# A change to a kernel

A Trainium2 kernel in Tile for eight cores. Each change is traced through the code before it is run; then its result is given, and at the end why.

## The inputs

From the reference program:

~~~python
D_MODEL = 1024
BATCH = 1
SEQ = 1024
DEPTH = 1
HEAD_DIM = 64
SWA_Q_HEADS = 8
SWA_KV_HEADS = 2
SWA_GROUP = SWA_Q_HEADS // SWA_KV_HEADS
WINDOW = 128
SWA_BLOCK = 128
DIFF_HEADS = 4
DIFF_QBLOCK = 128
ROPE_THETA = 10000.0
N_EXPERTS = 32
TOP_K = 4
D_FF = D_MODEL
SWIGLU_LIMIT = 7.0
SWIGLU_ALPHA = 1.702
MOE_BLOCK = 128
RMS_EPS = 1e-5
SWA_Q_W = SWA_Q_HEADS * HEAD_DIM
SWA_KV_W = SWA_KV_HEADS * HEAD_DIM
DIFF_QK_W = DIFF_HEADS * 2 * HEAD_DIM
DIFF_V_W = DIFF_HEADS * 2 * HEAD_DIM
IN_SPLITS = (SWA_Q_W, SWA_KV_W, SWA_KV_W, DIFF_QK_W, DIFF_QK_W, DIFF_V_W, D_MODEL, D_MODEL)
IN_WIDTH = sum(IN_SPLITS)
kernel_name = "hybrid_swa_sink_diffattn_gated_moe"
_drawn_inputs = setup_float32
def setup_float32(seed: int = 0) -> dict:
    key = jax.random.key(0)
    ks = jax.random.split(key, 22)
    n = lambda k, shape, s: jax.random.normal(k, shape, jnp.float32) * s
    L, D, E, F = DEPTH, D_MODEL, N_EXPERTS, D_FF
    return {
        "x": n(ks[0], (BATCH, SEQ, D), 1.0),
        "attn_norm_g": 1.0 + n(ks[1], (L, D), 0.01),
        "w_in": n(ks[2], (L, D, IN_WIDTH), D ** -0.5),
        "b_in": n(ks[3], (L, IN_WIDTH), 0.02),
        "swa_sinks": n(ks[4], (L, SWA_Q_HEADS), 0.5),
        "diff_lambda_q1": n(ks[5], (L, HEAD_DIM), 0.1),
        "diff_lambda_k1": n(ks[6], (L, HEAD_DIM), 0.1),
        "diff_lambda_q2": n(ks[7], (L, HEAD_DIM), 0.1),
        "diff_lambda_k2": n(ks[8], (L, HEAD_DIM), 0.1),
        "diff_subln_g": 1.0 + n(ks[9], (L, 2 * HEAD_DIM), 0.01),
        "w_swa_out": n(ks[10], (L, SWA_Q_W, D), SWA_Q_W ** -0.5),
        "w_diff_out": n(ks[11], (L, DIFF_V_W, D), DIFF_V_W ** -0.5),
        "w_o": n(ks[12], (L, D, D), D ** -0.5),
        "ffn_norm_g": 1.0 + n(ks[13], (L, D), 0.01),
        "router_w": n(ks[14], (L, D, E), D ** -0.5),
        "router_b": n(ks[15], (L, E), 0.01),
        "w1": n(ks[16], (L, E, D, 2 * F), D ** -0.5),
        "b1": n(ks[17], (L, E, 2 * F), 0.01),
        "w2": n(ks[18], (L, E, F, D), F ** -0.5),
        "b2": n(ks[19], (L, E, D), 0.01),
        "final_norm_g": 1.0 + n(ks[20], (D,), 0.01),
    }
def setup_float32(seed=0):
    import zlib
    import numpy as np
    out = dict(_drawn_inputs(seed))
    spreads = {}
    factors = {'swa_sinks': 7.391,
     'diff_lambda_q1': 29.08,
     'diff_subln_g': 7.894,
     'b1': 8.0,
     'b2': 46.537,
     'final_norm_g': 200.0,
     'ffn_norm_g': 2.922,
     'router_b': 8.872}
    for name, (base, spread) in spreads.items():
        noise = np.random.default_rng([zlib.crc32(name.encode()), seed]).standard_normal(out[name].shape)
        drawn = base * np.exp(spread * noise) if base else spread * noise
        out[name] = __import__('jax').numpy.asarray(drawn.astype(out[name].dtype))
    for name, factor in factors.items():
        out[name] = (out[name] * factor).astype(out[name].dtype)
    return out
def setup_inputs():
    return {k: jnp.asarray(v).astype(jnp.bfloat16) for k, v in setup_float32(0).items()}
~~~

## The kernel

This version passes the check below.

~~~python
import math
import ml_dtypes
import numpy as np
import concourse.bass as bass
from concourse import mybir
F32 = mybir.dt.float32
BF16 = mybir.dt.bfloat16
FP16 = mybir.dt.float16
U32 = mybir.dt.uint32
I32 = mybir.dt.int32
ACT = mybir.ActivationFunctionType
ALU = mybir.AluOpType
AX = mybir.AxisListType
SEQ = 1024
D = 1024
NT = 8
EPS = 1e-5
NE = 8
NEG = -1.0e30
GROUPS = [list(range(8))]
def input_shard_spec():
    ax = ("core_a", "core_b", "hbm")
    return {
        "w1": (None, ax[:2], None, None),
        "b1": (None, ax[:2], None),
        "w2": (None, ax[:2], ax[2], None),
    }
def _tables():
    pos = np.arange(SEQ, dtype=np.float32)
    inv = 10000.0 ** (-np.arange(0, 64, 2, dtype=np.float32) / 64)
    ang = pos[:, None] * inv[None, :].astype(np.float32)
    c, s = np.cos(ang).T, np.sin(ang).T
    c64 = np.concatenate([c, c], 0)
    s64 = np.concatenate([-s, s], 0)
    tab = np.stack([np.concatenate([c64, c64], 0), np.concatenate([s64, s64], 0)], 1)
    return tab.astype(np.float16)
def _bf_consts():
    i = np.arange(128)
    ident = np.eye(128)
    perm = np.zeros((128, 128))
    for m in range(128):
        g, r = divmod(m, 64)
        perm[g * 64 + (r + 32) % 64, m] = 1.0
    mprev = np.where(i[None, :] > i[:, None], 0.0, NEG)
    mcur = np.where(i[None, :] <= i[:, None], 0.0, NEG)
    tri = (i[:, None] < i[None, :]).astype(np.float64)
    ones = np.ones((128, 128))
    iota = np.broadcast_to(np.arange(128)[None, :], (128, 128))
    return np.concatenate([ident, perm, mprev, mcur, tri, ones, iota], 1).astype(ml_dtypes.bfloat16)
def _f_consts():
    p = np.arange(128)[:, None]
    thr = np.broadcast_to(np.array([128.0 * j for j in range(NT)] + [1e9])[None, :], (128, NT + 1))
    tokid = np.arange(NT)[None, :] * 128 + p
    return np.concatenate([thr, tokid, p, SEQ + p, -(SEQ + p)], 1).astype(np.float32)
def kernel(tc, ins, outs):
    nc = tc.nc
    out = outs[0]
    pid = nc.partition_id()
    x_d = ins["x"][0]
    w_in = ins["w_in"][0]
    b_in = ins["b_in"]
    tab_d = nc.inline_tensor(_tables(), name="rope_tab")
    cst_d = nc.inline_tensor(_bf_consts(), name="bf_consts")
    tok_d = nc.inline_tensor(_f_consts(), name="f_consts")
    hdram = nc.dram_tensor("h_all", [SEQ, D], BF16)
    hmine = nc.dram_tensor("h_mine", [128, D], BF16)
    ydram = nc.dram_tensor("y_part", [SEQ + 128, D], BF16)
    from contextlib import ExitStack
    with ExitStack() as stk:
        cp = stk.enter_context(tc.sbuf_pool(name="consts", bufs=1))
        wp = stk.enter_context(tc.sbuf_pool(name="wexp", bufs=1))
        ps = stk.enter_context(tc.psum_pool(name="ps", bufs=2))
        def psA():
            return ps.tile([128, 1024], F32, name="psA", tag="A")
        def psB():
            return ps.tile([128, 1024], BF16, name="psB", tag="B")
        def psC(shape):
            return ps.tile(shape, F32, name="psC", tag="C")
        cst = cp.tile([128, 7 * 128], BF16, name="cst")
        nc.scalar.dma_start(out=cst[:], in_=cst_d[:, :])
        ident = cst[:, 0:128]
        perm = cst[:, 128:256]
        mpc = cst[:, 256:512]
        mcur = cst[:, 384:512]
        tri = cst[:, 512:640]
        ones = cst[:, 640:768]
        iota = cst[:, 768:896]
        fc = cp.tile([128, 2 * NT + 4], F32, name="fc")
        nc.scalar.dma_start(out=fc[:], in_=tok_d[:, :])
        thr = fc[:, 0 : NT + 1]
        tokid = fc[:, NT + 1 : 2 * NT + 1]
        prow = fc[:, 2 * NT + 1 : 2 * NT + 2]
        dum = fc[:, 2 * NT + 2 : 2 * NT + 3]
        ndum = fc[:, 2 * NT + 3 : 2 * NT + 4]
        mhalf = cp.tile([128, 8], F32, name="mhalf")
        nc.vector.memset(mhalf[:], -0.5)
        x2 = cp.tile([128, D], F32, name="x2")
        gall = cp.tile([128, NT, 32], F32, name="gall")
        def rstd_of(pool, ssq, n, width, name):
            v = pool.tile([128, width], F32, name=name + "v")
            nc.vector.tensor_scalar(v[:], ssq, 1.0 / n, EPS, op0=ALU.mult, op1=ALU.add)
            r = pool.tile([128, width], F32, name=name + "r")
            nc.gpsimd.tensor_tensor(r[:], v[:], mhalf[:, 0:width], op=ALU.pow)
            return r
        half = pid % 2
        w1t, w2t = [None] * NE, [None] * NE
        def load_expert(pool, e):
            w1t[e] = pool.tile([128, 8, 1024], BF16, name=f"w1_{e}", tag=f"w1_{e % 6}")
            w2t[e] = pool.tile([128, 4, 1024], BF16, name=f"w2_{e}", tag=f"w2_{e % 6}")
            for i in range(2):
                nc.sync.dma_start(
                    out=w1t[e][:, :, i * 512 : (i + 1) * 512],
                    in_=ins["w1"][0, e][:, bass.ds(i * 1024 + half * 512, 512)].rearrange("(k p) c -> p k c", p=128),
                )
            nc.sync.dma_start(out=w2t[e][:], in_=ins["w2"][0, e].rearrange("(k p) c -> p k c", p=128))
        b1f = cp.tile([128, 8, NE], F32, name="b1f")
        with ExitStack() as fstk:
            fp = fstk.enter_context(tc.sbuf_pool(name="front", bufs=1))
            astk = fstk.enter_context(ExitStack())
            ap = astk.enter_context(tc.sbuf_pool(name="attn", bufs=1))
            wk = astk.enter_context(tc.sbuf_pool(name="work", bufs=2))
            gat = ap.tile([128, D], BF16, name="gat")
            nc.scalar.dma_start(out=gat[:], in_=ins["attn_norm_g"][0].partition_broadcast(128))
            wq = ap.tile([128, 8, 128], BF16, name="wq")
            wkk = ap.tile([128, 8, 128], BF16, name="wkk")
            wv = ap.tile([128, 8, 192], BF16, name="wv")
            def wcols(off, n):
                return w_in[:, bass.ds(off, n)].rearrange("(k p) c -> p k c", p=128)
            xs = []
            for t in range(NT):
                xt = wk.tile([128, D], BF16, name="xt", tag="xt", bufs=4)
                nc.sync.dma_start(out=xt[:], in_=x_d[t * 128 : (t + 1) * 128, :])
                xs.append(xt)
            nc.sync.dma_start(out=wq[:, :, 0:64], in_=wcols(768 + pid * 64, 64))
            nc.sync.dma_start(out=wq[:, :, 64:128], in_=wcols(pid * 64, 64))
            nc.sync.dma_start(out=wkk[:, :, 0:64], in_=wcols(1280 + pid * 64, 64))
            nc.sync.dma_start(out=wkk[:, :, 64:128], in_=wcols(512 + (pid // 4) * 64, 64))
            nc.sync.dma_start(out=wv[:, :, 0:128], in_=wcols(1792 + (pid // 2) * 128, 128))
            nc.sync.dma_start(out=wv[:, :, 128:192], in_=wcols(640 + (pid // 4) * 64, 64))
            bqk = fp.tile([128, 2], BF16, name="bqk")
            bcol = b_in.rearrange("a b -> b a")
            with nc.allow_non_contiguous_dma(reason="tiny bias columns"):
                nc.scalar.dma_start(out=bqk[0:64, 0:1], in_=bcol[bass.ds(768 + pid * 64, 64), :])
                nc.scalar.dma_start(out=bqk[64:128, 0:1], in_=bcol[bass.ds(pid * 64, 64), :])
                nc.scalar.dma_start(out=bqk[0:64, 1:2], in_=bcol[bass.ds(1280 + pid * 64, 64), :])
                nc.scalar.dma_start(out=bqk[64:128, 1:2], in_=bcol[bass.ds(512 + (pid // 4) * 64, 64), :])
            bqf = fp.tile([128, 2], F32, name="bqf")
            nc.vector.tensor_scalar(bqf[:, 0:1], bqk[:, 0:1], 0.125, None, op0=ALU.mult)
            nc.vector.tensor_copy(bqf[:, 1:2], bqk[:, 1:2])
            bv = fp.tile([128, 192], BF16, name="bv")
            nc.scalar.dma_start(out=bv[:, 0:128], in_=b_in[0, bass.ds(1792 + (pid // 2) * 128, 128)].partition_broadcast(128))
            nc.scalar.dma_start(out=bv[:, 128:192], in_=b_in[0, bass.ds(640 + (pid // 4) * 64, 64)].partition_broadcast(128))
            tab = ap.tile([128, 2, SEQ], FP16, name="tab")
            nc.scalar.dma_start(out=tab[:], in_=tab_d[:, :, :])
            sink = fp.tile([128, 1], BF16, name="sink")
            nc.scalar.dma_start(out=sink[:], in_=ins["swa_sinks"][0, bass.ds(pid, 1)].partition_broadcast(128))
            sinkf = fp.tile([128, 1], F32, name="sinkf")
            nc.vector.tensor_copy(sinkf[:], sink[:])
            lamv = fp.tile([128, 4, 64], BF16, name="lamv")
            for i, k in enumerate(("diff_lambda_q1", "diff_lambda_q2", "diff_lambda_k1", "diff_lambda_k2")):
                nc.scalar.dma_start(out=lamv[:, i, :], in_=ins[k][0].partition_broadcast(128))
            xl = fp.tile([128, D], BF16, name="xl")
            nc.scalar.dma_start(out=xl[:], in_=x_d[bass.ds(pid * 128, 128), :])
            wg = []
            for i in range(2):
                w = fp.tile([128, 8, D], BF16, name=f"wg{i}", tag="W16", bufs=2)
                nc.sync.dma_start(out=w[:], in_=w_in[:, 2304 + i * D : 2304 + (i + 1) * D].rearrange("(k p) c -> p k c", p=128))
                wg.append(w)
            bg = fp.tile([128, 2048], BF16, name="bg")
            nc.scalar.dma_start(out=bg[:], in_=b_in[0, 2304:4352].partition_broadcast(128))
            gsub = fp.tile([128, 128], BF16, name="gsub")
            nc.scalar.dma_start(out=gsub[:], in_=ins["diff_subln_g"][0].partition_broadcast(128))
            gff = fp.tile([128, D], BF16, name="gff")
            nc.scalar.dma_start(out=gff[:], in_=ins["ffn_norm_g"][0].partition_broadcast(128))
            rwb = fp.tile([128, 8, 32], BF16, name="rwb")
            nc.scalar.dma_start(out=rwb[:], in_=ins["router_w"][0].rearrange("(k p) c -> p k c", p=128))
            rb = fp.tile([128, 32], BF16, name="rb")
            nc.scalar.dma_start(out=rb[:], in_=ins["router_b"][0].partition_broadcast(128))
            b1r = fp.tile([NE, 1024], BF16, name="b1r")
            for i in range(2):
                nc.scalar.dma_start(out=b1r[:, i * 512 : (i + 1) * 512], in_=ins["b1"][0][:, bass.ds(i * 1024 + half * 512, 512)])
            tpb = psB()
            for j in range(8):
                nc.tensor.transpose(tpb[:, j * NE : (j + 1) * NE], b1r[:, j * 128 : (j + 1) * 128], ident[0:NE, 0:NE])
            nc.vector.tensor_copy(b1f[:].rearrange("p j e -> p (j e)"), tpb[:, 0 : 8 * NE])
            nc.vector.tensor_scalar(b1f[:, 4:8, :], b1f[:, 4:8, :], 1.0, None, op0=ALU.add)
            zt = fp.tile([128, D], BF16, name="zt")
            nc.gpsimd.memset(zt[:], 0.0)
            for t in range(9):
                nc.gpsimd.dma_start(out=ydram[t * 128 : (t + 1) * 128, :], in_=zt[:])
            for e in range(3):
                load_expert(wp, e)
            lp = fp.tile([128, 2, 64], F32, name="lp")
            nc.vector.tensor_tensor(lp[:], lamv[:, 0:2, :], lamv[:, 2:4, :], op=ALU.mult)
            ls = fp.tile([128, 2], F32, name="ls")
            nc.vector.tensor_reduce(ls[:], lp[:], axis=AX.X, op=ALU.add)
            le = fp.tile([128, 2], F32, name="le")
            nc.scalar.activation(le[:], ls[:], ACT.Exp)
            lam_init = 0.8 - 0.6 * math.exp(0.0)
            nlam = fp.tile([128, 1], F32, name="nlam")
            nc.vector.tensor_tensor(nlam[:], le[:, 1:2], le[:, 0:1], op=ALU.subtract)
            nc.vector.tensor_scalar(nlam[:], nlam[:], -lam_init, None, op0=ALU.add)
            hT = ap.tile([128, 8, SEQ], BF16, name="hT")
            for t in range(NT):
                sq = wk.tile([128, D], BF16, name="sq", tag="sq", bufs=1)
                ss = wk.tile([128, 1], F32, name="ss", tag="ss")
                nc.scalar.activation(sq[:], xs[t][:], ACT.Square, accum_out=ss[:])
                r = rstd_of(wk, ss[:], D, 1, "n1")
                xn = wk.tile([128, D], BF16, name="xn", tag="xn")
                nc.vector.scalar_tensor_tensor(xn[:], xs[t][:], r[:, 0:1], gat[:], op0=ALU.mult, op1=ALU.mult)
                tp = psB()
                for k in range(8):
                    nc.tensor.transpose(tp[:, k * 128 : (k + 1) * 128], xn[:, k * 128 : (k + 1) * 128], ident)
                nc.any.tensor_copy(hT[:, :, t * 128 : (t + 1) * 128], tp[:].rearrange("p (k c) -> p k c", k=8))
            V = ap.tile([128, NT, 192], BF16, name="V")
            for t in range(NT):
                pv = psC([128, 192])
                for k in range(8):
                    nc.tensor.matmul(pv[:], lhsT=hT[:, k, t * 128 : (t + 1) * 128], rhs=wv[:, k, :], start=(k == 0), stop=(k == 7))
                nc.vector.tensor_tensor(V[:, t, :], pv[:], bv[:], op=ALU.add)
            qk = []
            for i, w in enumerate((wq, wkk)):
                pa = psA()
                for h in range(2):
                    for k in range(8):
                        nc.tensor.matmul(pa[:, h * 512 : (h + 1) * 512], lhsT=w[:, k, :], rhs=hT[:, k, h * 512 : (h + 1) * 512], start=(k == 0), stop=(k == 7))
                q0 = ap.tile([128, SEQ], BF16, name=f"q0_{i}", tag="q0")
                nc.scalar.activation(q0[:], pa[:], ACT.Identity, bias=bqf[:, i : i + 1], scale=(0.125 if i == 0 else 1.0))
                pr = psA()
                for h in range(2):
                    nc.tensor.matmul(pr[:, h * 512 : (h + 1) * 512], lhsT=perm, rhs=q0[:, h * 512 : (h + 1) * 512], start=True, stop=True)
                qr = ap.tile([128, SEQ], BF16, name=f"qr_{i}")
                for h in range(2):
                    hs = slice(h * 512, (h + 1) * 512)
                    ta = wk.tile([128, 512], F32, name="ta", tag="ta", bufs=1)
                    nc.vector.tensor_tensor(ta[:], q0[:, hs], tab[:, 0, hs], op=ALU.mult)
                    tb = wk.tile([128, 512], F32, name="tb", tag="tb", bufs=1)
                    nc.vector.tensor_tensor(tb[:], pr[:, hs], tab[:, 1, hs], op=ALU.mult)
                    nc.vector.tensor_tensor(qr[:, hs], ta[:], tb[:], op=ALU.add)
                qk.append(qr)
            qT, kT = qk
            hl = fp.tile([128, 8, 128], BF16, name="hl")
            nc.vector.tensor_copy(hl[:], hT[:, :, bass.ds(pid * 128, 128)])
            sg = fp.tile([128, 2048], BF16, name="sg")
            for i in range(2):
                pg = psA()
                for h in range(2):
                    for k in range(8):
                        nc.tensor.matmul(pg[:, h * 512 : (h + 1) * 512], lhsT=hl[:, k, :], rhs=wg[i][:, k, h * 512 : (h + 1) * 512], start=(k == 0), stop=(k == 7))
                for h in range(2):
                    gt = wk.tile([128, 512], F32, name="gt", tag="ta", bufs=1)
                    o = i * 1024 + h * 512
                    nc.vector.tensor_tensor(gt[:], pg[:, h * 512 : (h + 1) * 512], bg[:, o : o + 512], op=ALU.add)
                    nc.scalar.activation(sg[:, o : o + 512], gt[:], ACT.Sigmoid)
            wo = fp.tile([128, 8, D], BF16, name="wo", tag="W16", bufs=2)
            nc.sync.dma_start(out=wo[:], in_=ins["w_o"][0].rearrange("(k p) c -> p k c", p=128))
            wsd = fp.tile([128, 8, D], BF16, name="wsd", tag="W16", bufs=2)
            nc.sync.dma_start(out=wsd[:, 0:4, :], in_=ins["w_swa_out"][0].rearrange("(k p) c -> p k c", p=128))
            nc.sync.dma_start(out=wsd[:, 4:8, :], in_=ins["w_diff_out"][0].rearrange("(k p) c -> p k c", p=128))
            snd = fp.tile([128, NT, 192], BF16, name="snd")
            rcv = fp.tile([128, NT, 192], BF16, name="rcv")
            for n in range(NT):
                kn = (n + 1) * 128
                S = psA()
                for c0 in range(0, kn, 512):
                    c1 = min(kn, c0 + 512)
                    last = c1 == kn
                    nc.tensor.matmul(S[:, c0:c1], lhsT=qT[0:64, n * 128 : (n + 1) * 128], rhs=kT[0:64, c0:c1], start=True, stop=not last)
                    if last:
                        nc.tensor.matmul(S[:, kn - 128 : kn], lhsT=ident, rhs=mcur, start=False, stop=True)
                nm = wk.tile([128, 1], F32, name="nm", tag="nm")
                nc.vector.tensor_reduce(nm[:], S[:, 0:kn], axis=AX.X, op=ALU.max, negate=True)
                P = wk.tile([128, SEQ], BF16, name="P", tag="P")
                rs = wk.tile([128, 1], F32, name="rs", tag="rs")
                nc.scalar.activation(P[:, 0:kn], S[:, 0:kn], ACT.Exp, bias=nm[:, 0:1], accum_out=rs[:])
                ri = wk.tile([128, 1], F32, name="ri", tag="ri")
                nc.vector.reciprocal(ri[:], rs[:])
                tp = psB()
                for j in range(n + 1):
                    nc.tensor.transpose(tp[:, j * 128 : (j + 1) * 128], P[:, j * 128 : (j + 1) * 128], ident)
                PT = wk.tile([128, SEQ], BF16, name="PT", tag="PT")
                nc.any.tensor_copy(PT[:, 0:kn], tp[:, 0:kn])
                po = psC([128, 128])
                for j in range(n + 1):
                    nc.tensor.matmul(po[:], lhsT=PT[:, j * 128 : (j + 1) * 128], rhs=V[:, j, 0:128], start=(j == 0), stop=(j == n))
                nc.vector.tensor_scalar(snd[:, n, 0:128], po[:], ri[:, 0:1], None, op0=ALU.mult)
                k0 = 128 if n == 0 else 0
                S2 = psC([128, 256])
                nc.tensor.matmul(S2[:, k0:256], lhsT=qT[64:128, n * 128 : (n + 1) * 128], rhs=kT[64:128, n * 128 - 128 + k0 : n * 128 + 128], start=True, stop=False)
                nc.tensor.matmul(S2[:, k0:256], lhsT=ident, rhs=mpc[:, k0:256], start=False, stop=True)
                m2 = wk.tile([128, 1], F32, name="m2", tag="m2")
                nc.vector.tensor_reduce(m2[:], S2[:, k0:256], axis=AX.X, op=ALU.max)
                nm2 = wk.tile([128, 1], F32, name="nm2", tag="nm2")
                nc.vector.tensor_scalar(nm2[:], m2[:], sinkf[:, 0:1], -1.0, op0=ALU.max, op1=ALU.mult)
                P2 = wk.tile([128, 256], BF16, name="P2", tag="P2")
                rs2 = wk.tile([128, 1], F32, name="rs2", tag="rs2")
                nc.scalar.activation(P2[:, k0:256], S2[:, k0:256], ACT.Exp, bias=nm2[:, 0:1], accum_out=rs2[:])
                es = wk.tile([128, 1], F32, name="es", tag="es")
                nc.scalar.activation(es[:], sinkf[:], ACT.Exp, bias=nm2[:, 0:1])
                ri2 = wk.tile([128, 1], F32, name="ri2", tag="ri2")
                nc.vector.tensor_tensor(ri2[:], rs2[:], es[:], op=ALU.add)
                nc.vector.reciprocal(ri2[:], ri2[:])
                tp2 = psB()
                for j in range(k0 // 128, 2):
                    nc.tensor.transpose(tp2[:, j * 128 : (j + 1) * 128], P2[:, j * 128 : (j + 1) * 128], ident)
                PT2 = wk.tile([128, 256], BF16, name="PT2", tag="PT2")
                nc.any.tensor_copy(PT2[:, k0:256], tp2[:, k0:256])
                po2 = psC([128, 64])
                for j in range(k0 // 128, 2):
                    nc.tensor.matmul(po2[:], lhsT=PT2[:, j * 128 : (j + 1) * 128], rhs=V[:, n - 1 + j, 128:192], start=(j == k0 // 128), stop=(j == 1))
                nc.vector.tensor_scalar(snd[:, n, 128:192], po2[:], ri2[:, 0:1], None, op0=ALU.mult)
            with tc.collective(replica_groups=GROUPS, shared_outs=[rcv[:]], sems=1) as cc:
                (rs_,) = cc.sems
                inc = cc.remote_dma_broadcast_einops(rcv[:], snd[:], remote_sem=rs_, rearrange="R P S F -> S P R F")
                cc.wait_inc(rs_, inc, acquire=[rcv[:]])
            astk.close()
            mp = fstk.enter_context(tc.sbuf_pool(name="mixp", bufs=1))
            rd = rcv[:].rearrange("p (h c) f -> p h c f", c=2)
            ob = mp.tile([128, 4, 128], F32, name="ob")
            nc.vector.scalar_tensor_tensor(ob[:], rd[:, :, 1, 0:128], nlam[:, 0:1], rd[:, :, 0, 0:128], op0=ALU.mult, op1=ALU.add)
            obq = mp.tile([128, 4, 128], F32, name="obq")
            nc.vector.tensor_tensor(obq[:], ob[:], ob[:], op=ALU.mult)
            oss = mp.tile([128, 4], F32, name="oss")
            nc.vector.tensor_reduce(oss[:], obq[:], axis=AX.X, op=ALU.add)
            orr = rstd_of(mp, oss[:], 128, 4, "on")
            obn = mp.tile([128, 4, 128], BF16, name="obn")
            gs8 = mp.tile([128, 128], F32, name="gs8")
            nc.vector.tensor_scalar(gs8[:], gsub[:], 1.0 - lam_init, None, op0=ALU.mult)
            for h in range(4):
                nc.vector.scalar_tensor_tensor(obn[:, h, :], ob[:, h, :], orr[:, h : h + 1], gs8[:], op0=ALU.mult, op1=ALU.mult)
            osw = mp.tile([128, 512], BF16, name="osw")
            nc.vector.tensor_copy(osw[:].rearrange("p (r f) -> p r f", r=8), rcv[:, :, 128:192])
            tp = psB()
            for j in range(4):
                nc.tensor.transpose(tp[:, j * 128 : (j + 1) * 128], osw[:, j * 128 : (j + 1) * 128], ident)
                nc.tensor.transpose(tp[:, 512 + j * 128 : 512 + (j + 1) * 128], obn[:, j, :], ident)
            oT = mp.tile([128, 1024], BF16, name="oT")
            nc.vector.tensor_copy(oT[:], tp[:])
            mix = mp.tile([128, 1024], F32, name="mix")
            pya = psA()
            for h in range(2):
                for k in range(4):
                    nc.tensor.matmul(pya[:, h * 512 : (h + 1) * 512], lhsT=oT[:, k * 128 : (k + 1) * 128], rhs=wsd[:, k, h * 512 : (h + 1) * 512], start=(k == 0), stop=(k == 3))
            nc.vector.tensor_tensor(mix[:], pya[:], sg[:, 0:1024], op=ALU.mult)
            pyb = psA()
            for h in range(2):
                for k in range(4):
                    nc.tensor.matmul(pyb[:, h * 512 : (h + 1) * 512], lhsT=oT[:, 512 + k * 128 : 512 + (k + 1) * 128], rhs=wsd[:, 4 + k, h * 512 : (h + 1) * 512], start=(k == 0), stop=(k == 3))
            mxb = mp.tile([128, 1024], F32, name="mxb")
            nc.vector.tensor_tensor(mxb[:], pyb[:], sg[:, 1024:2048], op=ALU.mult)
            mixb = mp.tile([128, 1024], BF16, name="mixb")
            nc.vector.tensor_tensor(mixb[:], mix[:], mxb[:], op=ALU.add)
            tp = psB()
            for k in range(8):
                nc.tensor.transpose(tp[:, k * 128 : (k + 1) * 128], mixb[:, k * 128 : (k + 1) * 128], ident)
            mT = mp.tile([128, 1024], BF16, name="mT")
            nc.vector.tensor_copy(mT[:], tp[:])
            po = psA()
            for h in range(2):
                for k in range(8):
                    nc.tensor.matmul(po[:, h * 512 : (h + 1) * 512], lhsT=mT[:, k * 128 : (k + 1) * 128], rhs=wo[:, k, h * 512 : (h + 1) * 512], start=(k == 0), stop=(k == 7))
            nc.vector.tensor_tensor(x2[:], po[:], xl[:], op=ALU.add)
            sq = mp.tile([128, D], BF16, name="sq", tag="sq")
            ss2 = mp.tile([128, 1], F32, name="ss2")
            nc.scalar.activation(sq[:], x2[:], ACT.Square, accum_out=ss2[:])
            r2 = rstd_of(mp, ss2[:], D, 1, "n2")
            h2f = mp.tile([128, D], F32, name="h2f")
            nc.vector.scalar_tensor_tensor(h2f[:], x2[:], r2[:, 0:1], gff[:], op0=ALU.mult, op1=ALU.mult)
            h2b = mp.tile([128, D], BF16, name="h2b")
            nc.vector.tensor_copy(h2b[:], h2f[:])
            nc.sync.dma_start(out=hmine[:, :], in_=h2b[:])
            identf = mp.tile([128, 128], F32, name="identf")
            nc.vector.tensor_copy(identf[:], ident)
            ptf = psA()
            for k in range(8):
                nc.tensor.transpose(ptf[:, k * 128 : (k + 1) * 128], h2f[:, k * 128 : (k + 1) * 128], identf[:])
            h2T = mp.tile([128, D], F32, name="h2T")
            nc.vector.tensor_copy(h2T[:], ptf[:])
            rwf = mp.tile([128, 8, 32], F32, name="rwf")
            nc.vector.tensor_copy(rwf[:], rwb[:])
            pl = psC([128, 32])
            for k in range(8):
                nc.tensor.matmul(pl[:], lhsT=h2T[:, k * 128 : (k + 1) * 128], rhs=rwf[:, k, :], start=(k == 0), stop=(k == 7))
            lg = mp.tile([128, 32], F32, name="lg")
            nc.vector.tensor_tensor(lg[:], pl[:], rb[:], op=ALU.add)
            t8 = mp.tile([128, 8], F32, name="t8")
            nc.vector.max(t8[:], lg[:])
            nmx = mp.tile([128, 1], F32, name="nmx")
            nc.vector.tensor_scalar(nmx[:], t8[:, 0:1], -1.0, None, op0=ALU.mult)
            ex = mp.tile([128, 32], F32, name="ex")
            nc.scalar.activation(ex[:], lg[:], ACT.Exp, bias=nmx[:, 0:1])
            em = mp.tile([128, 32], F32, name="em")
            es4 = mp.tile([128, 1], F32, name="es4")
            nc.vector.scalar_tensor_tensor(em[:], lg[:], t8[:, 3:4], ex[:], op0=ALU.is_ge, op1=ALU.mult, accum_out=es4[:])
            re4 = mp.tile([128, 1], F32, name="re4")
            nc.vector.reciprocal(re4[:], es4[:])
            G = mp.tile([128, 32], F32, name="G")
            nc.vector.tensor_scalar(G[:], em[:], re4[:, 0:1], None, op0=ALU.mult)
            with tc.collective(replica_groups=GROUPS, shared_outs=[gall[:], hdram[:, :]], sems=2) as cc:
                sa, sb = cc.sems
                ia = cc.remote_dma_broadcast_einops(gall[:], G[:], remote_sem=sa, repeat="R p f -> S p R f")
                ib = cc.remote_dma_broadcast_einops(hdram[:, :].flatten(), hmine[:, :].flatten(), remote_sem=sb, repeat="R c -> S (R c)")
                cc.wait_inc(sa, ia, acquire=[gall[:]])
                cc.wait_inc(sb, ib, acquire=[hdram[:, :]])
            b2s = mp.tile([32, D], BF16, name="b2s")
            nc.scalar.dma_start(out=b2s[:], in_=ins["b2"][0])
            Gb = mp.tile([128, 32], BF16, name="Gb")
            nc.vector.tensor_copy(Gb[:], G[:])
            tpg = psB()
            nc.tensor.transpose(tpg[0:32, 0:128], Gb[:], ident)
            GT = mp.tile([32, 128], BF16, name="GT")
            nc.vector.tensor_copy(GT[:], tpg[0:32, 0:128])
            pb = psA()
            for h in range(2):
                nc.tensor.matmul(pb[:, h * 512 : (h + 1) * 512], lhsT=GT[:], rhs=b2s[:, h * 512 : (h + 1) * 512], start=True, stop=True)
            nc.vector.tensor_tensor(x2[:], x2[:], pb[:], op=ALU.add)
        wp2 = stk.enter_context(tc.sbuf_pool(name="wexp2", bufs=1, reuse_waits="tile"))
        for e in range(3, 6):
            load_expert(wp2, e)
        dp = stk.enter_context(tc.sbuf_pool(name="disp", bufs=1))
        mstk = stk.enter_context(ExitStack())
        mk = mstk.enter_context(tc.sbuf_pool(name="moe", bufs=2))
        g4 = dp.tile([128, NT, NE], F32, name="g4")
        nc.vector.tensor_copy(g4[:], gall[:, :, bass.ds((pid // 2) * NE, NE)])
        mb = dp.tile([128, NT, NE], BF16, name="mb")
        nc.vector.tensor_scalar(mb[:], g4[:], 0.0, None, op0=ALU.is_gt)
        pp = psC([128, NT, NE])
        nc.tensor.matmul(pp[:], lhsT=tri, rhs=mb[:], start=True, stop=False)
        for kt in range(NT - 1):
            n = NT - 1 - kt
            nc.tensor.matmul(pp[:, kt + 1 :, :], lhsT=ones, rhs=mb[:, kt : kt + 1, :].to_broadcast([128, n, NE]), start=False, stop=(kt == NT - 2))
        pc = psC([128, NE])
        for kt in range(NT):
            nc.tensor.matmul(pc[:], lhsT=ones, rhs=mb[:, kt, :], start=(kt == 0), stop=(kt == NT - 1))
        cnt = dp.tile([128, NE], F32, name="cnt")
        nc.vector.tensor_copy(cnt[:], pc[:])
        jb = dp.tile([128, NE, NT], F32, name="jb")
        nc.vector.tensor_tensor(jb[:], cnt[:].unsqueeze(2).to_broadcast([128, NE, NT]), thr[:, 0:NT].unsqueeze(1).to_broadcast([128, NE, NT]), op=ALU.is_gt)
        nbf = dp.tile([128, NE], F32, name="nbf")
        nc.vector.tensor_reduce(nbf[:], jb[:], axis=AX.X, op=ALU.add)
        nbi = dp.tile([128, NE], I32, name="nbi")
        nc.vector.tensor_copy(nbi[:], nbf[:])
        nblk = [nc.values_load(nbi[0:1, e : e + 1], min_val=0, max_val=NT) for e in range(NE)]
        posm = dp.tile([128, NT, NE], F32, name="posm")
        nc.vector.scalar_tensor_tensor(posm[:], pp[:], 1.0, mb[:], op0=ALU.add, op1=ALU.mult)
        nc.vector.tensor_scalar(posm[:], posm[:], -1.0, None, op0=ALU.add)
        NK = NT * NE
        posf = posm[:].rearrange("p t e -> p (t e)")
        ge = dp.tile([128, NK, NT + 1], F32, name="ge")
        nc.vector.tensor_tensor(ge[:], posf.unsqueeze(2).to_broadcast([128, NK, NT + 1]), thr.unsqueeze(1).to_broadcast([128, NK, NT + 1]), op=ALU.is_ge)
        bsum = dp.tile([128, NK], F32, name="bsum")
        nc.vector.tensor_reduce(bsum[:], ge[:, :, 1:NT], axis=AX.X, op=ALU.add)
        rr = dp.tile([128, NK], F32, name="rr")
        nc.vector.scalar_tensor_tensor(rr[:], bsum[:], -128.0, posf, op0=ALU.mult, op1=ALU.add)
        boh = dp.tile([128, NK, NT], F32, name="boh")
        nc.vector.tensor_tensor(boh[:], ge[:, :, 0:NT], ge[:, :, 1 : NT + 1], op=ALU.subtract)
        bv2 = dp.tile([128, NK, NT, 2], FP16, name="bv2")
        nc.vector.tensor_tensor(bv2[:, :, :, 0].rearrange("p (t e) b -> p t (e b)", t=NT), boh[:].rearrange("p (t e) b -> p t (e b)", t=NT), tokid.unsqueeze(2).to_broadcast([128, NT, NE * NT]), op=ALU.mult)
        nc.vector.tensor_tensor(bv2[:, :, :, 1], boh[:], g4[:].rearrange("p t e -> p (t e)").unsqueeze(2).to_broadcast([128, NK, NT]), op=ALU.mult)
        idxg = dp.tile([128, NE, NT], U32, name="idxg")
        idxs = dp.tile([128, NE, NT], U32, name="idxs")
        gate = dp.tile([128, NE, NT], F32, name="gate")
        pi = psC([128, NE, NT, 2])
        val = dp.tile([128, NE, NT], F32, name="val")
        rb_ = dp.tile([128, NT], F32, name="rb_")
        nc.vector.tensor_scalar(rb_[:], thr[:, 0:NT], prow[:, 0:1], None, op0=ALU.add)
        nc.vector.tensor_tensor(val[:], cnt[:].unsqueeze(2).to_broadcast([128, NE, NT]), rb_[:].unsqueeze(1).to_broadcast([128, NE, NT]), op=ALU.is_gt)
        nc.vector.tensor_scalar(val[:], val[:], ndum[:, 0:1], dum[:, 0:1], op0=ALU.mult, op1=ALU.add)
        def index(es):
            for e in es:
                roh = mk.tile([128, NT, 128], BF16, name="roh", tag="roh")
                for kt in range(NT):
                    c = kt * NE + e
                    nc.vector.tensor_scalar(roh[:, kt, :], iota, rr[:, c : c + 1], None, op0=ALU.is_equal)
                for kt in range(NT):
                    nc.tensor.matmul(pi[:, e, :, :], lhsT=roh[:, kt, :], rhs=bv2[:, kt * NE + e, :, :], start=(kt == 0), stop=(kt == NT - 1))
            sl = slice(es[0], es[-1] + 1)
            nc.vector.tensor_copy(idxg[:, sl, :], pi[:, sl, :, 0])
            nc.vector.tensor_tensor(idxs[:, sl, :], pi[:, sl, :, 0], val[:, sl, :], op=ALU.add)
            nc.vector.tensor_copy(gate[:, sl, :], pi[:, sl, :, 1])
        def gather(ix, tag="xg"):
            xgt = mk.tile([128, D], BF16, name="xgt", tag=tag, bufs=2)
            nc.gpsimd.indirect_dma_start(
                out=xgt[:], out_offset=None, in_=hdram[:, :],
                in_offset=bass.IndirectOffsetOnAxis(ap=ix, axis=0),
            )
            return xgt
        def block(e, xgt, gcol, icol):
            xT = mk.tile([128, 8, 128], BF16, name="xT", tag="xT")
            tp = psB()
            for k in range(8):
                nc.tensor.transpose(tp[:, k * 128 : (k + 1) * 128], xgt[:, k * 128 : (k + 1) * 128], ident)
            nc.vector.tensor_copy(xT[:].rearrange("p k c -> p (k c)"), tp[:])
            aT = mk.tile([128, 4, 128], BF16, name="aT", tag="aT")
            for j in range(4):
                pg = psC([128, 2, 128])
                for i in range(2):
                    for k in range(8):
                        nc.tensor.matmul(pg[:, i, :], lhsT=w1t[e][:, k, i * 512 + j * 128 : i * 512 + (j + 1) * 128], rhs=xT[:, k, :], start=(k == 0), stop=(k == 7))
                gc = mk.tile([128, 128], F32, name="gc", tag="gc")
                nc.vector.tensor_scalar(gc[:], pg[:, 0, :], b1f[:, j, e : e + 1], 7.0, op0=ALU.add, op1=ALU.min)
                sgm = mk.tile([128, 128], F32, name="sgm", tag="sgm")
                nc.scalar.activation(sgm[:], gc[:], ACT.Sigmoid, scale=1.702)
                ud = mk.tile([128, 128], F32, name="ud", tag="ud")
                nc.vector.tensor_scalar(ud[:], pg[:, 1, :], b1f[:, 4 + j, e : e + 1], 8.0, op0=ALU.add, op1=ALU.min)
                tt = mk.tile([128, 128], F32, name="tt", tag="tt")
                nc.gpsimd.tensor_tensor(tt[:], gc[:], sgm[:], op=ALU.mult)
                nc.vector.scalar_tensor_tensor(aT[:, j, :], ud[:], -6.0, tt[:], op0=ALU.max, op1=ALU.mult)
            py = psA()
            for h in range(2):
                for k in range(4):
                    nc.tensor.matmul(py[:, h * 512 : (h + 1) * 512], lhsT=aT[:, k, :], rhs=w2t[e][:, k, h * 512 : (h + 1) * 512], start=(k == 0), stop=(k == 3))
            ys = mk.tile([128, D], BF16, name="ys", tag="ys")
            nc.scalar.mul(ys[:], py[:], gcol)
            nc.gpsimd.indirect_dma_start(
                out=ydram[:, :],
                out_offset=bass.IndirectOffsetOnAxis(ap=icol, axis=0),
                in_=ys[:],
                in_offset=None,
                compute_op=ALU.add,
            )
        index([0, 1])
        xg = {}
        for e in (0, 1):
            for b in (0, 1):
                xg[e, b] = gather(idxg[:, e, b : b + 1], f"xg{b}")
        index(list(range(2, NE)))
        for e in range(NE):
            block(e, xg[e, 0], gate[:, e, 0:1], idxs[:, e, 0:1])
            with tc.If(nblk[e] > 1):
                block(e, xg[e, 1], gate[:, e, 1:2], idxs[:, e, 1:2])
                with tc.If(nblk[e] > 2):
                    block(e, gather(idxg[:, e, 2:3], "xg2"), gate[:, e, 2:3], idxs[:, e, 2:3])
                    with tc.For_i(3, nblk[e], 1) as i:
                        cc_ = mk.tile([128, 1], F32, name="cc_", tag="cc_")
                        nc.vector.tensor_copy(cc_[:], gate[:, e, bass.ds(i, 1)])
                        ig = mk.tile([128, 1], U32, name="ig", tag="ig")
                        nc.vector.tensor_copy(ig[:], idxg[:, e, bass.ds(i, 1)])
                        ic = mk.tile([128, 1], U32, name="ic", tag="ic")
                        nc.vector.tensor_copy(ic[:], idxs[:, e, bass.ds(i, 1)])
                        block(e, gather(ig[:], "xg2"), cc_[:, 0:1], ic[:])
            if e < 2:
                load_expert(wp, 6 + e)
            if e + 2 < NE:
                for b in (0, 1):
                    xg[e + 2, b] = gather(idxg[:, e + 2, b : b + 1], f"xg{b}")
        mstk.close()
        ep = stk.enter_context(tc.sbuf_pool(name="fin", bufs=1))
        yr = ep.tile([128, D], BF16, name="yr")
        with tc.collective(replica_groups=GROUPS, shared_outs=[yr[:]], shared_ins=[ydram[0:SEQ, :]], sems=1) as cc:
            (rs_,) = cc.sems
            inc = cc.remote_dma_broadcast_einops(yr[:], ydram[0:SEQ, :], remote_sem=rs_, reduce="R (S p) f -> S p f", op=ALU.add)
            cc.wait_inc(rs_, inc, acquire=[yr[:]], acquire_for_writing=[ydram[0:SEQ, :]])
        nc.vector.tensor_tensor(x2[:], x2[:], yr[:], op=ALU.add)
        sq = ep.tile([128, D], BF16, name="sqf")
        ss3 = ep.tile([128, 1], F32, name="ss3")
        nc.scalar.activation(sq[:], x2[:], ACT.Square, accum_out=ss3[:])
        r3 = rstd_of(ep, ss3[:], D, 1, "n3")
        gfin = ep.tile([128, D], BF16, name="gfin")
        nc.scalar.dma_start(out=gfin[:], in_=ins["final_norm_g"][:].partition_broadcast(128))
        fo = ep.tile([128, D], BF16, name="fo")
        nc.vector.scalar_tensor_tensor(fo[:], x2[:], r3[:, 0:1], gfin[:], op0=ALU.mult, op1=ALU.mult)
        fall = ep.tile([128, NT, D], BF16, name="fall")
        with tc.collective(replica_groups=GROUPS, shared_outs=[fall[:]], sems=1) as cc:
            (rs_,) = cc.sems
            inc = cc.remote_dma_broadcast_einops(fall[:], fo[:], remote_sem=rs_, repeat="R p f -> S p R f")
            cc.wait_inc(rs_, inc, acquire=[fall[:]])
        nc.sync.dma_start(out=out[0].rearrange("(r p) f -> p r f", p=128), in_=fall[:])
~~~

## The check

Each version is built for the chip and then run in the instruction-level simulator with its race detector on. The run must end, and the outputs must be finite and agree with the reference within bounds. A version can fail by a data race, a semaphore race, a deadlock, NaN or inf, wrong values, a read of memory that it has not written, or a refusal by the build. The simulator fills memory that was never written with NaN and refuses most reads of bytes that still belong to an earlier tile. Tile gives a tile its slot at its first write; tiles of one tag take their slots in the order in which the code first writes them, while other ready work may be reordered; a deadlock over slots is found when the kernel is built. The race detector takes semaphore waits and drains, with what follows from them, as order. Queue order serves between TensorE's matmuls and transposes, except in the row-tile case below; on another engine it does not order a compute instruction's write after an earlier compute instruction's read, whatever the distance. It also counts as data races, when nothing orders them, two engines on one PSUM bank and 32-partition quadrant, reads included; two matmuls from different row tiles of one tiling mode into one bank and quadrant; and two Pool instructions in which different Q7 cores both read or both write the same 16 partitions, the cores being counted from each operand's start partition. A wait on an engine's compute instruction covers its earlier compute instructions. Most reads of SBUF or PSUM bytes last written under another tensor's name are refused, padding included.

## Change 1, to the kernel above

~~~diff
--- before.py
+++ after.py
@@ -485,15 +485,21 @@
                 in_offset=bass.IndirectOffsetOnAxis(ap=ix, axis=0),
             )
             return xgt
-        def block(e, xgt, gcol, icol):
-            xT = mk.tile([128, 8, 128], BF16, name="xT", tag="xT")
+        def up(xgt, tag):
+            xT = mk.tile([128, 8, 128], BF16, name="xT", tag=tag)
             tp = psB()
             for k in range(8):
                 nc.tensor.transpose(tp[:, k * 128 : (k + 1) * 128], xgt[:, k * 128 : (k + 1) * 128], ident)
-            nc.vector.tensor_copy(xT[:].rearrange("p k c -> p (k c)"), tp[:])
+            xf = xT[:].rearrange("p k c -> p (k c)")
+            nc.vector.tensor_copy(xf[:, 0:512], tp[:, 0:512])
+            nc.scalar.copy(xf[:, 512:1024], tp[:, 512:1024])
+            return xT
+        def first(e, xT):
             aT = mk.tile([128, 4, 128], BF16, name="aT", tag="aT")
             for j in range(4):
-                pg = psC([128, 2, 128])
+                if j % 2 == 0:
+                    pgg = psC([128, 2, 2, 128])
+                pg = pgg[:, j % 2, :, :]
                 for i in range(2):
                     for k in range(8):
                         nc.tensor.matmul(pg[:, i, :], lhsT=w1t[e][:, k, i * 512 + j * 128 : i * 512 + (j + 1) * 128], rhs=xT[:, k, :], start=(k == 0), stop=(k == 7))
@@ -504,14 +510,17 @@
                 ud = mk.tile([128, 128], F32, name="ud", tag="ud")
                 nc.vector.tensor_scalar(ud[:], pg[:, 1, :], b1f[:, 4 + j, e : e + 1], 8.0, op0=ALU.add, op1=ALU.min)
                 tt = mk.tile([128, 128], F32, name="tt", tag="tt")
-                nc.gpsimd.tensor_tensor(tt[:], gc[:], sgm[:], op=ALU.mult)
-                nc.vector.scalar_tensor_tensor(aT[:, j, :], ud[:], -6.0, tt[:], op0=ALU.max, op1=ALU.mult)
+                nc.vector.scalar_tensor_tensor(tt[:], ud[:], -6.0, gc[:], op0=ALU.max, op1=ALU.mult)
+                nc.gpsimd.tensor_tensor(aT[:, j, :], tt[:], sgm[:], op=ALU.mult)
+            return aT
+        def second(e, aT, gcol, icol):
             py = psA()
-            for h in range(2):
-                for k in range(4):
+            for k in range(4):
+                for h in range(2):
                     nc.tensor.matmul(py[:, h * 512 : (h + 1) * 512], lhsT=aT[:, k, :], rhs=w2t[e][:, k, h * 512 : (h + 1) * 512], start=(k == 0), stop=(k == 3))
             ys = mk.tile([128, D], BF16, name="ys", tag="ys")
-            nc.scalar.mul(ys[:], py[:], gcol)
+            nc.scalar.mul(ys[:, 0:512], py[:, 0:512], gcol)
+            nc.vector.tensor_scalar(ys[:, 512:1024], py[:, 512:1024], gcol, None, op0=ALU.mult)
             nc.gpsimd.indirect_dma_start(
                 out=ydram[:, :],
                 out_offset=bass.IndirectOffsetOnAxis(ap=icol, axis=0),
@@ -519,31 +528,49 @@
                 in_offset=None,
                 compute_op=ALU.add,
             )
-        index([0, 1])
-        xg = {}
-        for e in (0, 1):
-            for b in (0, 1):
-                xg[e, b] = gather(idxg[:, e, b : b + 1], f"xg{b}")
-        index(list(range(2, NE)))
-        for e in range(NE):
-            block(e, xg[e, 0], gate[:, e, 0:1], idxs[:, e, 0:1])
-            with tc.If(nblk[e] > 1):
-                block(e, xg[e, 1], gate[:, e, 1:2], idxs[:, e, 1:2])
-                with tc.If(nblk[e] > 2):
-                    block(e, gather(idxg[:, e, 2:3], "xg2"), gate[:, e, 2:3], idxs[:, e, 2:3])
-                    with tc.For_i(3, nblk[e], 1) as i:
+        def col(tab, e, b):
+            return tab[:, e, b : b + 1]
+        NS = 5
+        def more(e, b, xT):
+            xg_n = gather(col(idxg, e, b + 1), "xg2") if b + 1 < NS else None
+            aT = first(e, xT)
+            xT_n = up(xg_n, "xT2") if b + 1 < NS else None
+            second(e, aT, col(gate, e, b), col(idxs, e, b))
+            with tc.If(nblk[e] > b + 1):
+                if b + 1 < NS:
+                    more(e, b + 1, xT_n)
+                else:
+                    with tc.For_i(NS, nblk[e], 1) as i:
                         cc_ = mk.tile([128, 1], F32, name="cc_", tag="cc_")
                         nc.vector.tensor_copy(cc_[:], gate[:, e, bass.ds(i, 1)])
                         ig = mk.tile([128, 1], U32, name="ig", tag="ig")
                         nc.vector.tensor_copy(ig[:], idxg[:, e, bass.ds(i, 1)])
                         ic = mk.tile([128, 1], U32, name="ic", tag="ic")
                         nc.vector.tensor_copy(ic[:], idxs[:, e, bass.ds(i, 1)])
-                        block(e, gather(ig[:], "xg2"), cc_[:, 0:1], ic[:])
+                        aT = first(e, up(gather(ig[:], "xg2"), "xT2"))
+                        second(e, aT, cc_[:, 0:1], ic[:])
+        index([0, 1])
+        xg = {}
+        def pre(e, b):
+            xg[e, b] = gather(col(idxg, e, b), f"xg{b}")
+        pre(0, 0)
+        pre(0, 1)
+        pre(1, 0)
+        index(list(range(2, NE)))
+        xT0 = up(xg[0, 0], "xT0")
+        for e in range(NE):
+            aT = first(e, xT0)
+            xT1 = up(xg[e, 1], "xT1")
+            if e + 1 < NE:
+                xT0 = up(xg[e + 1, 0], "xT0")
+                pre(e + 1, 1)
+            if e + 2 < NE:
+                pre(e + 2, 0)
+            second(e, aT, col(gate, e, 0), col(idxs, e, 0))
+            with tc.If(nblk[e] > 1):
+                more(e, 1, xT1)
             if e < 2:
                 load_expert(wp, 6 + e)
-            if e + 2 < NE:
-                for b in (0, 1):
-                    xg[e + 2, b] = gather(idxg[:, e + 2, b : b + 1], f"xg{b}")
         mstk.close()
         ep = stk.enter_context(tc.sbuf_pool(name="fin", bufs=1))
         yr = ep.tile([128, D], BF16, name="yr")
~~~

### Trace

1. Hunks in order.
 - `block` is split into `up(xgt, tag)`, `first(e, xT)` and `second(e, aT, gcol, icol)`. The `xT` tile takes its tag from the caller. The copy out of `tp` (tag B) is halved between VectorE and ScalarE.
 - In `first`, `pgg = psC([128, 2, 2, 128])` serves two values of j. `tt` moves to VectorE, and `aT` is now written by GpSimd in BF16.
 - In `second`, the loops over k and h are swapped. The evacuation of `py` (tag A) is halved between ScalarE and VectorE.
 - `more` recurses to `NS = 5` with tags "xg2" and "xT2", with a `For_i(NS, ...)` at the bottom.
 - The driver loop prefetches with `pre` and uses tags "xT0", "xT1", "xg0", "xg1".

2. Copy in `up`. `psB()` is [128, 1024] BF16, 2048 bytes, so one bank. `nc.vector.tensor_copy(xf[:, 0:512], tp[:, 0:512])` and `nc.scalar.copy(xf[:, 512:1024], tp[:, 512:1024])` read the same bank on all quadrants. Do they collide? The Trainium skill's PSUM page says two engines on one bank and quadrant collide even when both only read. Both reads are of one tile, however, and Tile serializes any same-bank pair of two engines within a tensor, so a semaphore stands between them. The halves lose overlap but not order. ScalarE may read BF16 from PSUM, and 1024 bytes is an aligned offset. Both halves of `xT` are written before the matmuls read it.

3. Bank of `pgg`. 2·2·128 F32 is 2048 bytes, exactly one bank. Trip j=0 writes columns 0:128 and then 128:256; j=1 writes 256:384 and then 384:512; j=2 takes a new tile. Each group of eight runs from `start=(k == 0)` to `stop=(k == 7)` before the next begins. Does the start for j=1 damage j=0? `first_mm` clears bits over the bank, not data, and the j=0 groups are finished. Nothing accumulates onto them later. The matmuls of j=1 and the VectorE reads of `pg[:, 0, :]` and `pg[:, 1, :]` for j=0 share a bank and a tensor, so Tile serializes them. `pgg` is bound at j=0 and j=2, before j=1 and j=3 use it.

4. Slots of tag C, two of them. The order is `pp`, `pc`, `pi`, then the `pgg` tiles. `pi` takes the slot of `pp` after `posm`; the first `pgg` takes that of `pc` after `cnt`. The second `pgg` needs the slot of `pi` or that of the first `pgg`; the last readers of `pi` are in `index(list(range(2, NE)))`, written before the driver loop. No cycle forms there. Total banks: A 2·2, B 2·1, C 2·1, eight in all.

5. Arithmetic in `first`. `gc = min(g + b, 7)`, `sgm = sigmoid(1.702·gc)`, `ud = min(u + b + 1, 8)`. The new line makes `tt = max(ud, -6)·gc` and then `aT = tt·sgm`. That is the old product in another order, still with one rounding to BF16. `nc.gpsimd.tensor_tensor(aT[:, j, :], tt[:], sgm[:], ...)` has only SBUF operands, as GpSimd requires. All of them start at partition 0, so core ranges agree. The VectorE inputs `ud` and `gc` start in one quadrant.

6. `second`. `py` is 4096 bytes, two banks; h=0 is bank 0 and h=1 is bank 1. With k outside, two groups are open at once: k=0 starts h=0, then h=1. Does the second start clear the first group's bits? The zero region is one 2 KiB bank, and the groups are in different banks, so each sum keeps its bits. The evacuation has ScalarE on bank 0 and VectorE on bank 1, hence no collision. `gcol` is a [128, 1] F32 SBUF scalar, legal for both engines. The scatter waits for both halves of `ys`.

7. Prefetch tags, two slots each.
 - xg0: `pre(0, 0)` and `pre(1, 0)` fill both. Trip e=0 runs `up(xg[1, 0])` and then `pre(2, 0)`, which takes the slot of `xg[0, 0]`, read by the `up` before the loop. At e=4, `pre(6, 0)` takes that of `xg[4, 0]`, read at e=3. At e=5, `pre(7, 0)` is the last.
 - xg1: `pre(0, 1)`; trip 0 reads it and issues `pre(1, 1)`; trip 6 issues `pre(7, 1)`; trip 7 reads it and issues none. Each key exists before its read.
 - xT0: tiles of experts 0 and 1 fill the slots. Trip 1 reads expert 1 in `first`, then writes expert 2 over expert 0, already consumed. At e=7, `first` uses what trip 6 made.
 - xT1: one tile per trip, last read in that trip's `If`.

8. Recursion, expert e with nblk = 7. `more(e, 1)` gathers block 2 and writes xT2; `more(e, 2)` reads it and writes block 3 to the other slot. `more(e, 3)` writes block 4 over block 2, whose reader `first` is earlier. `more(e, 4)` has b+1 = 5, gathers none, and runs `For_i(5, 7)` for blocks 5 and 6. Every block 0..6 is scattered once. With nblk = 2, `more(e, 1)` still gathers block 2. Are its indices initialised? `pi` covers all of [NE, NT], and unfilled rows give sums of zero, so row 0 of `hdram` is gathered and never used. Tiles written in an outer body and read in an inner `If` resemble `xg[e, 1]` in the old driver, and their accessors are traced in program order.

9. Weights. `load_expert(wp, 6 + e)` for e=0 overwrites tag w1_0. Expert 0 is read in `first`, `second` and `more`, all written above it, so the release covers them. Expert 1 is alike.

10. Scatter order. All scatters accumulate into `ydram`, a tracked tensor, so Tile orders them. Gathers read only `hdram`. Padding rows go to SEQ+p, unique within one DMA.

11. Space per partition at this point. Constants are about 7280 bytes. Six experts take 6·24576 = 147456. `disp` is about 8960. `moe` is roh 4096, xg 12288, xT 12288, aT 2048, four F32 tags 4096, ys 4096 and small ones 192, or 39104. The sum is about 202800 against about 212,800, about 10 KB spare.

12. Weighing. The riskiest new access is the pair of reads of one `tp` bank by VectorE and ScalarE. It is closed by both being accesses of the single tile `tp`, which Tile serializes by bank. Slots, accumulation groups, indices and space all close. The remaining risk is the deeper nesting of `If` around tiles. The forecast is a pass.

Verdict before the run: it passes the check (chance of passing: 82 in 100).

### Result

The version deadlocked.

~~~text
concourse.bass_interp.DeadlockException: Deadlock detected!
Tile xT_2031 (needed by I-1923, BassTileConditionalBlock from kernel.py::539) is waiting for a slot of tag 'xT2' of pool 'moe' (bufs=2); all of that tag's slots are held by xT_1761, xT_1896.
If the tiles on a line above must be live at the same time, raise bufs= for their tag or give some of them another tag.
Core 0, ins I-8566, BassTileRelease from test.py::544 deadlocked waiting for instruction I-1992, InstMatmult from kernel.py::505 to complete in instruction I-8566
Core 0, ins I-8566, BassTileRelease from test.py::544 deadlocked waiting for instruction I-2011, InstMatmult from kernel.py::505 to complete in instruction I-8566
Core 0, ins I-8566, BassTileRelease from concourse/ke
~~~

## Trying a fix

All slots of "xT2" are held: xT_2031 waits on xT_1761 and xT_1896. Line 539 is the `If` in `more`. The spacing of the numbers likely makes them blocks 4, 2 and 3 of one expert. `more` now writes `xT_n` before its `If`, but `first` reads it inside. The enclosing body sees that `If` as one unit, so the release waits for the whole block, deeper levels included. Block 2 therefore outlives blocks 3 and 4. The `For_i` adds another "xT2" tile while blocks 2, 3 and 4 are held: four slots, not two. Line 505, named for the release, is the matmul that reads `xT`; the message is cut there. `xg_n` and `aT` are consumed before the `If`; "xT1" has one nesting. Four buffers for "xT2" keep the prefetch.

~~~diff
--- before.py
+++ after.py
@@ -487,5 +487,5 @@
             return xgt
         def up(xgt, tag):
-            xT = mk.tile([128, 8, 128], BF16, name="xT", tag=tag)
+            xT = mk.tile([128, 8, 128], BF16, name="xT", tag=tag, bufs=4 if tag == "xT2" else 2)
             tp = psB()
             for k in range(8):
~~~

Three prefetched tiles and the loop's tile then each have a slot, and the loop releases its own tile on every trip. Two more buffers of 2048 bytes raise the total from 202800 to 206896 bytes against about 212,800, so about 6 KB stays free. PSUM is unchanged. The remaining risk is a second fault that the deadlock hid, since nothing was simulated: the split reads of `tp` or the nested blocks. A pass is likely. Chance of passing: 85 in 100.

The patched version passed the check.

The pass bears out that more slots for "xT2" end the deadlock, though the patched version was not run on a chip. It does not show separately that three would be too few; that rests on the count. The patch cures the fault and keeps the prefetch, at a price of 4096 bytes per partition. Calling `gather` and `up` for the next block inside the `If` is another place to mend, but gives up their overlap with `first` and `second`.

## Why change 1 failed

The deciding rule is Tile's scheduling: a release waits for every accessor of its tile, and an enclosing body orders an `If` as one unit. A tile wanted inside that unit cannot wait for a slot that only the unit's completion frees. Before the change `block` wrote and read its `xT` in one body, so no `xT` slot was held across an `If`. The order is fixed at build, whatever `nblk` is.

On a chip. The build stops while the instructions are being ordered, so no program exists and nothing reaches a chip.

The trace in hindsight. Step 8 went wrong. It reached the exact place, "`more(e, 3)` writes block 4 over block 2, whose reader `first` is earlier", and closed it by program order. It did not ask at which `If` level that reader stands. Counting the tiles whose readers lie in an `If` still open gives two holders for two slots before block 4 is written.

Its likeness to `xg[e, 1]` did not carry over either. In the old driver the next "xg1" write, `xg[e + 2, b] = gather(...)`, came after the outer `If` had closed.

Step 7 counted xg0, xg1, xT0 and xT1, but not "xT2" or "xg2". The latter closes, since each gather is read by `up` at its own level. Step 12's "Slots ... all close" rested on that gap. The space sum of step 11 recounts correctly, and its spare bytes hold the two added buffers.

To carry over. When a change writes a tile outside an `If` and reads it inside, count per tag the tiles whose readers lie in conditionals still open. Each holds a slot until its conditional ends, so the tag needs slots for all of them and one more for any tile of that tag that is written inside, in a loop too. Separate tags, or a write moved inside the `If`, lower the count.
